# Transformer encoder layer with two attention branches, gated projections and MLP

A Trainium2 kernel in Tile, and a series of changes to it. Each change is traced through the code, then its result is given.

The kernel keeps its fp32 precision by splitting the operands of its dense products into a rounded high part, copied on `A`, and a low part, subtracted on `V` or `G`, and by summing three products per chunk in PSUM. Dense projections are Python generators joined by `chain`, whose `hooks` resume the `y_pages` generators at chosen steps, so that they interleave with attention work. Several large products run as seven block products over sums and differences of quadrants. Intermediate activations such as `qs_b`, `y_a`, `h1d` and `h2d` go through DRAM tiles, and SBUF tiles rotate through a fixed number of slots per tag. The framework derives the semaphores from tile accesses and slot reuse, and `tc.issue_after` adds order edges on one engine.

## The inputs

The reference program's inputs, by name, type and shape:

~~~text
x: float32 [1, 2048, 1024]
norm_mix: float32 [1, 1024]
w_in: float32 [1, 1024, 4352]
b_gate: float32 [1, 2048]
sink: float32 [1, 8]
rpb: float32 [1, 8, 15, 31]
w_proj_a: float32 [1, 512, 1024]
w_proj_b: float32 [1, 512, 1024]
w_out: float32 [1, 1024, 1024]
norm_mlp: float32 [1, 1024]
w_up: float32 [1, 1024, 4096]
w_down: float32 [1, 4096, 1024]
norm_final: float32 [1024]
~~~

## The kernel

This version passes the check below. Parts that the changes do not touch are left out, as marked.

~~~python
from contextlib import ExitStack, nullcontext
import concourse.bass as bass
import concourse.tile as tile
from concourse import mybir
from concourse.masks import make_identity
from concourse._compat import with_exitstack
F32 = mybir.dt.float32
F32R = mybir.dt.float32r
AF = mybir.ActivationFunctionType
ALU = mybir.AluOpType
PSUM = bass.MemoryType.PSUM
DRAM = bass.MemoryType.DRAM
D = 1024
S = 2048
HD = 64
AH = 8
BH = 8
FF = 4096
EPS = 1e-6
P = 128
KC = D // P
NB = 4
BT = 512
ROWS = 32
GW = 64
NEG = -1.0e30
A_Q = 32
A_K = A_Q + 256
O_QA, O_KA, O_VA, O_QB, O_KB, O_VB, O_GA, O_GB = 0, 512, 640, 768, 1280, 1792, 2304, 3328
B_R0 = [0, 4, 12, 20]
B_NR = [12, 16, 16, 12]
B_C0 = [0, 8, 24, 40]
B_W = [24, 32, 32, 24]
B_USE = [(0, 1), (0, 2), (0, 2), (1, 2), (1, 2), (2, 2), (2, 2), (3, 1)]
T_ROWS = 26
T_RO = 12
T_COFF = [8, 8, 8, 15]
T_W = [24, 32, 32, 24]
JT = [0, 1, 1, 2]
IT = [0, 1, 1, 2]
# ... lines 41 to 76 left out
def encoder_layer(ctx, tc, x, norm_mix, w_in, b_gate, sink, rpb, w_pa, w_pb, w_out,
                  norm_mlp, w_up, w_down, norm_final, dist_a, mask_b, out):
    nc = tc.nc
    V, A, G, PE, SY = nc.vector, nc.scalar, nc.gpsimd, nc.tensor, nc.sync
    def pool(name, side=None, space=None, stack=None):
# ... lines 82 to 86 left out
        return (stack or ctx).enter_context(tc.tile_pool(name=name, bufs=1, **kw))
    def pools(stack, side, tags, name):
        return {t: pool(f"{name}_{t}", side=side, stack=stack) for t in tags}
# ... lines 90 to 94 left out
    def psum(tag, bufs):
        n_ps[0] += 1
        return pps[tag].tile([P, 512], F32, tag=tag, bufs=bufs, name=f"{tag}_{n_ps[0]}")
    n_t = [0]
    def T(pl, shape, dt, tag, bufs):
        n_t[0] += 1
        pl = pl[tag] if isinstance(pl, dict) else pl
        return pl.tile(shape, dt, tag=tag, bufs=bufs, name=f"{tag}_{n_t[0]}")
    ident = cp.tile([P, P], F32, name="ident")
    make_identity(nc, ident)
    g_mix = cp.tile([P, KC], F32, name="g_mix")
    bg = cp.tile([P, 24], F32, name="bg")
    sink_t = cp.tile([P, AH], F32, name="sink_t")
    half = cr.tile([P, 2], F32, name="power")
# ... lines 109 to 111 left out
    warm = cp.tile([P, 1], F32, name="warm")
    G.memset(warm, 1.0)
    A.activation(warm, warm, AF.Square)
    def flipped(t):
        (step, n), _ = t.ap
        return bass.AP(t.tensor, t.offset + P - 1, [[step, n], [P, 4], [-16, 8], [-1, 16]])
    def bcast(ap1d, n):
        return bass.AP(ap1d.tensor, ap1d.offset, [[0, P], [1, n]])
    qs_a = [[dp.tile([P, 4, 8, P], F32, name=f"qs_a{g}{m}") for m in range(2)] for g in range(2)]
    ks_a = [dp.tile([2, P, S // 2], F32, name=f"ks_a{m}") for m in range(2)]
    vs_a = [dp.tile([2, P, 8, P], F32, name=f"vs_a{m}") for m in range(2)]
    qs_b = [dp.tile([2, P, 4, 4, P], F32, name=f"qs_b{t}") for t in range(4)]
    ks_b = [dp.tile([2, P, S], F32, name=f"ks_b{t}") for t in range(4)]
    vs_b = [dp.tile([4 * GW, 4, 512], F32, name=f"vs_b{t}") for t in range(4)]
    h1d = [dp.tile([D, BT], F32, name=f"h1d{b}") for b in range(2)]
    zg = [[dp.tile([2, D, BT], F32, name=f"zg{b}")] for b in range(NB)]
    y_a = [dp.tile([256, S], F32, name=f"y_a{g}") for g in range(2)]
    pa_d = [dp.tile([D, BT], F32, name=f"pa{b}") for b in range(NB)]
    y_b = [dp.tile([P, S], F32, name=f"y_b{t}") for t in range(4)]
    x2d = [dp.tile([BT, D], F32, name=f"x2d{b}") for b in range(NB)]
    tabs = [dp.tile([BH, T_ROWS * w], F32, name=f"tab{n}") for n, w in enumerate((24, 32, 24))]
    pending = []
    def put(dst, src):
        pending.append((dst, src))
    def flush(keep=0, queue=A):
        while len(pending) > keep:
            queue.dma_start(*pending.pop(0))
    def split_weights(raw, hl, eng):
        A.copy(hl[:, 0], raw)
        eng.tensor_tensor(out=hl[:, 1], in0=raw, in1=hl[:, 0].bitcast(F32), op=ALU.subtract)
    def slice_of(parts, eng=None):
        return split_slice(load_slice(parts), eng)
    def load_slice(parts):
        raw = T(wp, [P, KC, P], F32, "raw", 3)
        at = 0
        for ap, n in parts:
            SY.dma_start(raw[:, at : at + n, :], ap.rearrange("(k p) f -> p k f", p=P))
            at += n
        return raw
    def split_slice(raw, eng=None):
        hl = T(wp, [P, 2, KC, P], F32R, "whl", 2)
        split_weights(raw, hl, eng or G)
        return hl
    def cols(w, c, n=P):
        return w[:, c : c + n]
    def mm3(ps, lh, ll, rh, rl, first, last):
        PE.matmul(ps, lh, rh, start=first, stop=False)
        PE.matmul(ps, lh, rl, start=False, stop=False)
        return PE.matmul(ps, ll, rh, start=False, stop=last).ins
    def feature_tile(ps, hl, pages):
        for _ in feature_steps(ps, hl, pages):
            pass
# ... lines 164 to 174 left out
    def load_tile(pl, tag, bufs, rows):
        t = T(pl, [P, D], F32, tag, bufs)
        last_dma[0] = SY.dma_start(t, rows).ins
        return t
# ... lines 179 to 189 left out
    def rstd_of(pl, t, jp=None, mean=False):
# ... lines 191 to 202 left out
        return r
    def normalised(pl, tiles, jp=None, by_scalar=False):
        for t in tiles:
            if by_scalar:
                A.activation(t, t, AF.Copy, scale=rstd_of(pl, t, jp, True))
            else:
                V.tensor_scalar(t, t, rstd_of(pl, t, jp), float(D) ** 0.5, ALU.mult, ALU.mult)
    def turned_out(d, ht, tiles, g, gain=None, queue=None):
        hv = ht.rearrange("p (j t c) -> p t j c", j=8, t=4)
        for t in range(4):
            V.transpose(out=hv[:, t], in_=tiles[t][:, g * 256 : (g + 1) * 256].rearrange("p (j c) -> p j c", j=8))
        h3 = ht.rearrange("p (j x) -> p j x", j=8)
        if gain is not None:
            (step, n), _ = gain.ap
            gv = bass.AP(gain.tensor, gain.offset + 8 * g, [[step, n], [1, 8], [0, P]])
            V.tensor_tensor(out=h3, in0=h3, in1=gv, op=ALU.mult)
        dv = d.rearrange("(j i) (a x) -> a i j x", i=32, a=4)
        for a in range(4):
            (queue or SY).dma_start(dv[a][:, 8 * g : 8 * g + 8], h3[32 * a : 32 * a + 32])
    def turned_gain(t, norm):
        for a in range(4):
            SY.dma_start(t[32 * a : 32 * a + 32, 32:64], norm[0].rearrange("(j i) -> j i", i=32))
        V.transpose(out=t[:, 0:32], in_=t[:, 32:64])
        return t[:, 0:32]
    def by_token(c):
        return c.rearrange("p (t a c) -> p t a c", t=4, a=4)
    def by_place(c):
        return c.rearrange("p (a t c) -> p t a c", t=4, a=4)
    def turned(ps, tiles, k):
        for t in range(4):
            PE.transpose(ps[:, t * P : (t + 1) * P], tiles[t][:, k * P : (k + 1) * P], ident)
    def add(eng, out, a, b, op=ALU.add):
        return eng.tensor_tensor(out=out, in0=a, in1=b, op=op).ins
    casts, copied = [], [None]
    def split(src, hi, lo, eng):
        casts.append(A.copy(hi, src).ins)
        return eng.tensor_tensor(out=lo, in0=src, in1=hi.bitcast(F32), op=ALU.subtract).ins
    def mm3s(ps, lh, ll, rh, rl, first, last):
        PE.matmul(ps, lh, rh, start=first, stop=False, skip_group_check=True)
        PE.matmul(ps, lh, rl, start=False, stop=False, skip_group_check=True)
        PE.matmul(ps, ll, rh, start=False, stop=last, skip_group_check=True)
    def halves(t):
        return t[:, 0:2], t[:, 2:4]
    def ring(stack, tag, shape, dt, bufs, side="right"):
        pl = pool(f"r_{tag}", side=side, stack=stack)
        return lambda: T(pl, shape, dt, tag, bufs)
    PAGE = [P, 4, BT]
# ... lines 250 to 257 left out
    def zbank(pl, bufs=1):
        n_ps[0] += 1
        return pl.tile([P, 512], F32, tag="b", bufs=bufs, name=f"zb_{n_ps[0]}")
# ... lines 261 to 275 left out
        def __missing__(self, tag):
            return self
        def tile(self, *a, **k):
            return zbank(tpool, 2)
# ... lines 280 to 292 left out
    ORDER = (1, 2, 5, 6, 7, 4, 3)
    def in_weights(c, w):
        return [row_half(c, w, p) for p in range(2)]
    def left_parts(src, w, eng):
        hl = in_whl()[:, :, :, 0:w]
        last_part[0] = split(src, hl[:, 0], hl[:, 1], eng)
        return hl
    last_part, last_low = [None], [None]
    def in_left(ws, w, skip=(), behind=None):
        a11, a21 = ws[0][:, :, 0:w], ws[0][:, :, w : 2 * w]
        a12, a22 = ws[1][:, :, 0:w], ws[1][:, :, w : 2 * w]
        def parts(src, eng):
            return left_parts(src, w, eng)
        s1, s2 = None, None
# ... lines 307 to 365 left out
    def is_v(col):
        return col == O_VA or O_VB <= col < O_GA
# ... lines 368 to 428 left out
    def scaled(out, ps, k):
        A.activation(out, ps, AF.Copy, scale=g_mix[:, k : k + 1])
    def scaled_less(out, ps, k, t):
        return V.scalar_tensor_tensor(out=out, in0=ps, scalar=g_mix[:, k : k + 1], in1=t, op0=ALU.mult,
                                      op1=ALU.subtract)
    QUADS = [(O_KA, P), (O_QA, 256), (O_QB, 256), (O_KB, 256), (O_VB, 256)]
    QUADS += [(O_GA + n * BT, 256) for n in range(4)]
    LATE = QUADS[len(QUADS) - 4 :]
    def row_half(c, w, p):
        t = kvw() if w == P else in_raw()
        SY.dma_start(t, w_in[0][p * BT : (p + 1) * BT, c : c + 2 * w].rearrange("(k p) f -> p k f", p=P))
        return t
# ... lines 441 to 473 left out
    def operands2():
        while True:
            yield ops2.pop(0)
# ... lines 477 to 487 left out
    for n in (5, 3, 6):
        right[n] = (in_page[n](), in_page[n]())
    def page_parts(n, t, eng):
        for s, h, l in zip(halves(t), *map(halves, right[n])):
            split(s, h, l, eng)
# ... lines 493 to 577 left out
    def h_pages(b):
        hi, lo = [], []
        for p in range(2):
            h, l = (T(hpl[2 * (b - 2) + p], PAGE, F32R, "hT", 2) for _ in range(2))
            for n, (hh, ll) in enumerate(zip(halves(h), halves(l))):
                raw = T(wp, [P, KC, P], F32, "raw", 3).rearrange("p (k a) c -> p k (a c)", k=2)
                r = p * BT + n * 256
                SY.dma_start(raw, h1d[b - 2][r : r + 256, :].rearrange("(k p) t -> p k t", p=P))
                for k in range(2):
                    gain = g_mix[:, p * 4 + n * 2 + k : p * 4 + n * 2 + k + 1]
                    A.activation(hh[:, k], raw[:, k], AF.Copy, scale=gain)
                    V.scalar_tensor_tensor(out=ll[:, k], in0=raw[:, k], scalar=gain, in1=hh[:, k].bitcast(F32),
                                           op0=ALU.mult, op1=ALU.subtract)
            hi.append(h)
            lo.append(l)
        hp[b] = hi, lo
    h_pages(2)
    def qk_tile(col, scale, tiled=False):
        raw = load_slice([(cols(w_in[0], col), KC)])
        yield
        hl = split_slice(raw, V if col == O_KA else G)
        yield
        for b in (2, 3):
            ps = psum("mm", 2)
            yield from feature_steps(ps, hl, hp[b])
            out = qk_parts(col, b, ps, T(wp, [P, 2, BT], F32, "z", 3))
            def store(out=out):
                for dst, t in out:
                    SY.dma_start(dst, t)
            if col < O_QB:
                store()
            else:
                owed.append(store)
            yield
    def v_tile(col):
        raw = load_slice([(cols(w_in[0], col), KC)])
        yield
        hl = split_slice(raw, V if col == O_VA else G)
        yield
        for b in (2, 3):
            ps = psum("mm", 2)
            yield from feature_steps(ps, hl, hp[b])
            vt = T(wp, [P, 2, BT], F32, "z", 3)[:, 0]
            A.copy(vt, ps)
            def finish(b=b, vt=vt):
                out = v_parts(col, b, vt, psum("mm", 2), T(wp, [P, 2, BT], F32, "z", 3).rearrange("p a b -> p (a b)"))
                for dst, t in out:
                    SY.dma_start(dst, t)
            owed.append(finish)
            yield
    bias_a = [None] * 2
    head_of = T(ap_, [P, 4], F32, "byhead", 1)
# ... lines 630 to 635 left out
    def make_bias_a(g):
        t = T(ap_, [P, A_K], F32, f"biasa{g}", 1)
        SY.dma_start(t, dist_a)
        G.tensor_scalar(t, t, slope[:, g : g + 1], 1.0, ALU.mult, ALU.mult)
        bias_a[g] = t
    began, shares = [], []
# ... lines 642 to 657 left out
    def behind_parts():
        both = ExitStack()
        for ins in (cast[0], low[0]):
            both.enter_context(tc.issue_after(ins))
        return both
    def in_turn():
        return tc.issue_after(issued[0]) if issued[0] else nullcontext()
    class Unit:
        def __init__(self, g, i):
            self.g, self.i = g, i
            self.c0, self.c1 = (1 if i == 0 else 0), (2 if i == 15 else 3)
            self.span = [(max(u * A_Q, self.c0 * P), min(u * A_Q + A_K, self.c1 * P)) for u in range(4)]
        def load(self):
            self.by_head = T(ap_, [P, 4, P], F32, "qraw", 3)
            self.s = sas[len(began) % 4]
            began.append(SY.dma_start(self.by_head, qs_a[self.g][self.i // 8][:, :, self.i % 8]).ins)
        def order(self):
            self.q = T(ap_, [P, 4, 4, A_Q], F32R, "qa", 2)
            G.tensor_copy(out=self.q.rearrange("p u h q -> p h u q"),
                          in_=self.by_head.rearrange("p h (u q) -> p h u q", u=4))
# ... lines 678 to 765 left out
        def product(self, kind, todo):
# ... lines 767 to 780 left out
            by_u = po.rearrange("p (u h q) -> p h u q", u=4, h=4)
            A.copy(t4, by_u[64:128])
            V.tensor_tensor(out=t4, in0=by_u[0:64], in1=t4, op=ALU.add)
            flush(queue=SY)
            put(y_a[g].rearrange("(h d) t -> d h t", d=64)[:, :, i * P : (i + 1) * P],
                t.rearrange("d (h q) -> d h q", h=4))
    def chain(gens, hooks):
        for k, g in enumerate(gens):
            if k + 2 < len(gens):
                next(gens[k + 2])
            if 0 < k < len(gens) - 1:
                next(gens[k + 1])
            for n, step in enumerate(g):
                if (k, n) in hooks:
                    next(hooks[k, n])
                yield step
    ya_pages = {}
    def y_pages(b):
        raws = [T(bp, [P, 2, BT], F32, "yst", 2) for _ in range(2)]
        for c in range(4):
            SY.dma_start(raws[c // 2][:, c % 2], y_a[c // 2][(c % 2) * P : (c % 2 + 1) * P, b * BT : (b + 1) * BT])
        yield
        h, l = ya_pages[b] = [T(hpl[2 + b % 2], PAGE, F32R, "hT", 2) for _ in range(2)]
        for c in range(4):
            split(raws[c // 2][:, c % 2], h[:, c], l[:, c], V)
        yield
    def proj_pair(m, n):
        raw = T(wp, [P, KC, P], F32, "raw", 3)
        SY.dma_start(raw.rearrange("p (k a) c -> p k (a c)", a=2),
                     w_pa[0][:, n * 256 : (n + 1) * 256].rearrange("(k p) c -> p k c", p=P))
        yield
        hl = split_slice(raw).rearrange("p z (k a) c -> p z k (a c)", a=2)
        yield
        for b in (2 * m, 2 * m + 1):
            yh, yl = ya_pages[b]
            for f in (2 * n, 2 * n + 1):
                ps = psum("mm", 2)
                at = slice(f % 2 * P, (f % 2 + 1) * P)
                both = T(wp, [P, 2, BT], F32, "z", 3)
                z = both[:, 0]
                if b < 2:
                    SY.dma_start(both[:, 1], zg[b][0][0, f * P : (f + 1) * P, :])
                for c in range(4):
                    issued[0] = mm3(ps, hl[:, 0, c, at], hl[:, 1, c, at], yh[:, c], yl[:, c], c == 0, c == 3)
                    if owed and c == (1 if m + n == b % 2 == f % 2 == 0 else 2):
                        owed.pop()()
                    if c < 3:
                        yield "step"
                if b < 2:
                    V.tensor_tensor(out=z, in0=ps, in1=both[:, 1], op=ALU.mult)
                else:
                    A.copy(z, ps)
                owed.append(lambda b=b, f=f, z=z: SY.dma_start(pa_d[b][f * P : (f + 1) * P, :], z))
                yield
    dense = [qk_tile(O_KA, 1.0), v_tile(O_VA)]
    dense += [qk_tile(O_QA + t * P, 0.125) for t in range(4)]
    for t in range(4):
        dense.append(qk_tile(O_KB + t * P, 0.125))
        dense.append(qk_tile(O_QB + t * P, 1.0, tiled=True))
        dense.append(v_tile(O_VB + t * P))
    first = len(dense)
    dense += [proj_pair(m, n) for m in range(2) for n in range(4)]
    blocks = [y_pages(b) for b in range(NB)]
    hooks = {(first - 2, 0): blocks[0], (first - 1, 11): blocks[0], (first, 0): blocks[1], (first, 4): blocks[1],
             (first + 1, 8): blocks[2], (first + 3, 8): blocks[2], (first + 4, 0): blocks[3], (first + 4, 4): blocks[3]}
    for n in (0, 0, 1):
        next(dense[n])
    h_pages(3)
    next(dense[1])
    fill = chain(dense, hooks)
    make_bias_a(1)
    for g in (1, 0):
        load_kv(g, 0)
    units = [Unit(g, i) for g in (1, 0) for i in range(7)] + [Unit(g, i) for g in range(2) for i in range(7, 16)]
    AHEAD, PLAIN, SCORE, STEP = 3, 24 * KC, 0.27, 0.68
    FIRST = {(0, 2): 16, (1, 0): 17, (1, 2): 18, (2, 0): 20, (2, 2): 22, (3, 0): 24}
    def prepare(n):
        if n + 2 < len(units):
            units[n + 2].load()
        if n + 1 < len(units):
            units[n + 1].order()
# ... lines 862 to 952 left out
    class Near:
        def __init__(self, n, h, j):
            self.n, self.h, self.j = n, h, j
            self.w, self.jt = B_W[j], JT[j]
        def load(self, bias):
            self.k, self.bias = kbs[self.h], bias if self.j == 2 else make_bias_b(self.h, self.jt)
            return self.bias
        def load_q(self, both=False):
            self.q = T(bp, [P, 2, 4, P], F32R, f"qb{self.n % 3}", 1)
            SY.dma_start(self.q[:, 0].bitcast(F32), qs_b[self.h // 2][self.h % 2][:, :, self.j])
            for a in (0, 64) if both else ():
                SY.dma_start(self.q[a : a + 64, 1].bitcast(F32), qs_b[self.h // 2][self.h % 2][64 - a : 128 - a, :, self.j])
        def swap(self):
            q = self.q
            for a in (0, 64):
                V.tensor_copy(out=q[a : a + 64, 1], in_=q[64 - a : 128 - a, 0].bitcast(F32))
        def load_v(self):
            w, e = self.w, self.h % 2
            self.v = T(bp, [P, 8, P], F32R, f"vb{self.n % 3}", 1)
            SY.dma_start(self.v[: 4 * w].rearrange("p (b c) d -> p b (c d)", b=4).bitcast(F32),
                         vs_b[self.h // 2][4 * B_C0[self.j] : 4 * (B_C0[self.j] + w), :, e * 256 : e * 256 + 256])
# ... lines 974 to 996 left out
        def weigh(self, us):
# ... lines 998 to 1008 left out
            for i in range(4):
                n = B_NR[i] * w
                last_share[0] = G.tensor_scalar(s[i][:, :n], s[i][:, :n], ri[:, i : i + 1], 1.0, ALU.mult, ALU.mult).ins
        def turn(self, pair):
            w, kp = self.w, 4 * self.w
            pt = psum("pt", 2)
# ... lines 1015 to 1032 left out
            return ph, pl, pieces
        def product(self, pair, ph, pl, pieces):
            kp = 4 * self.w
            if pair == 0:
# ... lines 1037 to 1039 left out
            def one(x, c, i0, ni, o, z, src):
                issued[0] = PE.matmul(po[:, i0 * P : (i0 + ni) * P], self.v[:kp, c, :], src[:kp, o : o + ni * P],
                                      start=pair == x == z == 0, stop=(c == 7 and z == 1), skip_group_check=True).ins
# ... lines 1043 to 1070 left out
    def leave():
        while leaving:
            with behind_parts_b():
                leaving.pop(0).leave()
    def behind_parts_b():
        both = ExitStack()
        for ins in last_parts[0]:
            both.enter_context(tc.issue_after(ins))
        return both
# ... lines 1080 to 1153 left out
        def __init__(self, tag):
            self.tag = tag
        def tile(self, *a, **k):
            return psum(self.tag, 2)
# ... lines 1158 to 1164 left out
    def in_whl():
        n_left[0] += 1
        return whl1() if n_left[0] % 3 == 0 else T(wp, [P, 2, KC, P], F32R, "whl", 2).rearrange("p z (k a) c -> p z k (a c)", a=2)
    right = {1: (hp[2][0][0], hp[2][1][0]), 2: (hp[2][0][1], hp[2][1][1])}
    def behind_last():
        both = ExitStack()
        for ins in last_parts[0]:
            both.enter_context(tc.issue_after(ins))
        return both
    def rows_of(j, p, k):
        return h1d[j][(4 * p + k) * P : (4 * p + k + 1) * P, :]
    def part(n, k, t):
        split(t, right[n][0][:, k], right[n][1][:, k], V)
    def late_pages():
        lows = []
# ... lines 1180 to 1182 left out
        for k, lo in enumerate(lows):
            for j in range(2):
                SY.dma_start(lo[:, j * BT : (j + 1) * BT], rows_of(j, 0, k))
        right[5] = gpage[5](), gpage[5]()
        for k, lo in enumerate(lows):
            b11, b12 = lo[:, 0:BT], lo[:, BT:D]
            A.activation(lo, lo, AF.Copy, scale=g_mix[:, k : k + 1])
            add(V, b11, b12, b11, ALU.subtract)
            part(5, k, b11)
        yield
        for n in (6, 7):
            right[n] = gpage[n](), gpage[n]()
        def late(j, k):
            t = T(wp, [P, KC, P], F32, "raw", 3).rearrange("p a b -> p (a b)")[:, 0:BT]
            SY.dma_start(t, rows_of(j, 1, k))
            return t, g_mix[:, 4 + k : 5 + k]
        def less(n, k, o, a, gain, t):
            V.scalar_tensor_tensor(out=o, in0=a, scalar=gain, in1=t, op0=ALU.mult, op1=ALU.subtract)
            part(n, k, o)
        for k, lo in enumerate(lows):
            t1, b12 = lo[:, 0:BT], lo[:, BT:D]
            b22, gain = late(1, k)
            less(6, k, t1, b22, gain, t1)
            less(7, k, b12, b22, gain, b12)
        yield
        right[4] = gpage[4](), gpage[4]()
        for k, lo in enumerate(lows):
            b21, gain = late(0, k)
            less(4, k, b21, b21, gain, lo[:, 0:BT])
        right[3] = [T(hpl[3], PAGE, F32R, "hT", 2) for _ in range(2)]
        for k in range(4):
            b22, gain = late(1, k)
            h, l = right[3][0][:, k], right[3][1][:, k]
            A.activation(h, b22, AF.Copy, scale=gain)
            V.scalar_tensor_tensor(out=l, in0=b22, scalar=gain, in1=h.bitcast(F32), op0=ALU.mult, op1=ALU.subtract)
    first_block[0] = 2
    wo = []
    def load_wo(n):
        t = T(hpl[n // 2], PAGE, F32R, "hT", 2).rearrange("p (z a) c -> p z (a c)", z=2)
        raw = T(p4x, [P, D], F32, "xr", 5) if n > 3 else T(wp, [P, KC, P], F32, "raw", 3).rearrange("p a b -> p (a b)")
        SY.dma_start(raw, w_out[0][n * P : (n + 1) * P, :])
        A.copy(t[:, 0], raw)
        V.tensor_tensor(out=t[:, 1], in0=raw, in1=t[:, 0].bitcast(F32), op=ALU.subtract)
        wo.append(t)
# ... lines 1227 to 1236 left out
    for _ in fill:
        pass
    while owed:
        owed.pop()()
    next(pages, None)
    for q in range(len(LATE)):
        if q:
            lf = list(in_left(ws, 256))
        if q + 1 < len(LATE):
            ws = in_weights(*LATE[q + 1])
        for n, _ in zip(ORDER, in_quad(*LATE[q], iter(lf), right, yb_, zb_, xb)):
            if q == len(LATE) - 1 and n == 2:
                for k in range(4):
                    load_wo(k)
    s_g.close()
    s_pg = ExitStack()
    p4 = pools(s_pg, "right", ("pa", "page", "yraw", "z", "ht"), "m")
    def load_y(b):
        h = T(p4, [P, 4, BT], F32R, "page", 2)
        l = T(p4, [P, 4, BT], F32R, "page", 2)
        for c in range(4):
            raw = T(p4, [P, BT], F32, "yraw", 6)
            last_dma[0] = SY.dma_start(raw, y_b[c][:, b * BT : (b + 1) * BT]).ins
            hc, lc = (t[:, c].rearrange("p (r j c) -> p j r c", r=8, j=4) for t in (h, l))
            raw = flipped(raw)
            with behind_last() if b == 0 else nullcontext():
                A.copy(hc, raw)
                V.tensor_tensor(out=lc, in0=raw, in1=hc.bitcast(F32), op=ALU.subtract)
        return h, l
    parts_a = {}
    def part_a(b, f):
        y = parts_a[b, f] = T(p4, [P, BT], F32, "pa", 8)
        SY.dma_start(y, pa_d[b][f * P : (f + 1) * P, :])
        if b >= 2:
            g = T(p4, [P, BT], F32, "z", 4)
            SY.dma_start(g, zg[b][0][0, f * P : (f + 1) * P, :])
            A.activation(g, g, AF.Sigmoid, bias=bg[:, f : f + 1])
            V.tensor_tensor(out=y, in0=y, in1=g, op=ALU.mult)
    def slice_b(f):
        raw = T(wp, [P, KC, P], F32, "raw", 3)
        SY.dma_start(raw.rearrange("p (k a) c -> p k (a c)", a=2),
                     w_pb[0][:, f * P : (f + 2) * P].rearrange("(k p) c -> p k c", p=P))
        return split_slice(raw, V).rearrange("p z (k a) c -> p z k (a c)", a=2)
    for f in range(8):
        part_a(0, f)
    first_y = load_y(0)
    first_load = last_dma[0]
    h2d = [dp.tile([D, BT], F32, name=f"h2d{b}") for b in range(NB)]
# ... lines 1285 to 1294 left out
        def tile(self, *a, **k):
            return psum("av", 1)
    def x2_tiles(pl, tag, bufs, b):
        return [load_tile(pl, tag, bufs, x2d[b][t * P : (t + 1) * P]) for t in range(4)]
    pms = []
    n_b = [0]
    def bank():
        n_b[0] += 1
        return pms[(n_b[0] - 1) % 8].tile([P, 512], F32, tag="b", bufs=1, name=f"b_{n_b[0]}")
    ats = [None] + [[dp.tile([P, 2, BT], F32, name=f"at{n}_{k}") for k in range(16)] for n in range(1, 8)]
    s_up = ExitStack()
    up_page, up_rings = {}, {}
    def up_homes(*tags):
        made = {}
        for t in tags:
# ... lines 1310 to 1313 left out
            if t[:2] == "bh":
                up_page[int(t[2])] = made[t]
        up_rings.update(made)
    n_whl = [0]
    def up_whl():
        n_whl[0] += 1
        return (up_rings["whla"] if n_whl[0] % 3 == 1 else up_rings["whlb"])()
    def up_weights(q):
        ws = []
        for p in range(2):
            w = up_rings["raw"]()
            SY.dma_start(w, w_up[0][p * BT : (p + 1) * BT, q * BT : (q + 1) * BT].rearrange("(k p) f -> p k f", p=P))
            ws.append(w)
        return ws
    def up_left(ws, behind=None):
        a11, a21 = ws[0][:, :, 0:256], ws[0][:, :, 256:512]
        a12, a22 = ws[1][:, :, 0:256], ws[1][:, :, 256:512]
        out = {}
        def parts(src, eng):
            hl = up_whl()
            split(src, hl[:, 0], hl[:, 1], eng)
            return hl
        with tc.issue_after(behind) if behind else nullcontext():
            out[1] = parts(a11, V)
        s1 = up_rings["S"]()
        with tc.issue_after(behind) if behind else nullcontext():
            add(V, s1, a21, a22)
        out[5] = parts(s1, V)
        add(V, a21, a11, a21, ALU.subtract)
        s2 = up_rings["S"]()
        add(V, s2, a22, a21, ALU.subtract)
        out[6] = parts(s2, V)
        out[2] = parts(a12, V)
        out[7] = parts(a21, V)
        out[4] = parts(a22, V)
        add(V, a12, a12, s2, ALU.subtract)
        out[3] = parts(a12, V)
        return out
    h2s_d = {n: dp.tile([BT, BT], F32, name=f"h2sum{n}") for n in (5, 6, 7, 4)}
    h2p_d = {n: [dp.tile([BT, BT], F32, name=f"h2part{n}{z}") for z in range(2)] for n in (1, 5)}
    stored = [None]
    def parts_ahead(n):
        src = h2d[2] if n == 1 else h2s_d[n]
        for k in range(4):
            lo, hi = up_rings["chunk"](), up_rings["chunk"]()
            with tc.issue_after(stored[0]) if k == 0 and stored[0] else nullcontext():
                SY.dma_start(lo, src[k * P : (k + 1) * P, :])
            yield
            A.copy(hi.bitcast(F32R), lo)
            V.tensor_tensor(out=lo.bitcast(F32R), in0=lo, in1=hi, op=ALU.subtract)
            for z, t in enumerate((hi, lo)):
                SY.dma_start(h2p_d[n][z][k * P : (k + 1) * P, :], t)
    def with_gain(t, k):
        A.activation(t, t, AF.Copy, scale=g_mlp[:, k : k + 1])
    def ahead(k):
        b = {}
        for j, p in ((0, 0), (1, 0), (1, 1), (0, 1)):
            b[p, j] = up_rings["chunk"]()
            with tc.issue_after(stored[0]):
                SY.dma_start(b[p, j], h2d[2 + j][p * BT + k * P : p * BT + (k + 1) * P, :])
        t1, t3, t2, t4 = b[0, 0], b[0, 1], b[1, 1], b[1, 0]
        for n, out, x, y in ((5, t1, t3, t1), (7, t3, t2, t3), (6, t2, t2, t1), (4, t4, t4, t2)):
            yield
            if n == 5:
                for p in range(2):
                    with_gain(b[p, 1], p * 4 + k)
            add(V, out, x, y, ALU.subtract)
            SY.dma_start(h2s_d[n][k * P : (k + 1) * P, :], out)
    page_done = [None]
    def up_right(m):
        right = {}
        def block(b, j, p):
            SY.dma_start(b, h2d[2 * m + j][p * BT : (p + 1) * BT, :].rearrange("(k p) t -> p k t", p=P))
            return b
        def parts(n, src):
            hi, lo = up_page[n](), up_page[n]()
            for s, h, l in zip(halves(src), halves(hi), halves(lo)):
                last = split(s, h, l, V)
            right[n] = (hi, lo)
            page_done[0] = last
        def less(out, a, c):
            for o, x, y in zip(halves(out), halves(a), halves(c)):
                add(V, o, x, y, ALU.subtract)
        def made(n):
            b = up_rings["raw"]()
            SY.dma_start(b, h2s_d[n].rearrange("(k p) t -> p k t", p=P))
            return b
        def loaded(n):
            right[n] = up_page[n](), up_page[n]()
            for t, d in zip(right[n], h2p_d[n]):
                SY.dma_start(t.bitcast(F32), d.rearrange("(k p) t -> p k t", p=P))
        if m:
            yield
            loaded(1)
            loaded(5)
            parts(6, made(6))
            yield right
            parts(2, block(up_rings["raw"](), 0, 1))
            parts(7, made(7))
            parts(4, made(4))
            b22 = block(up_rings["rb"](), 1, 1)
            for k in range(4):
                with_gain(b22[:, k], 4 + k)
            parts(3, b22)
            return
        b11 = block(up_rings["raw"](), 0, 0)
        yield
        b12 = block(up_rings["raw"](), 1, 0)
        t = up_rings["raw"]()
        less(t, b12, b11)
        parts(1, b11)
        parts(5, t)
        yield
        b22 = block(up_rings["raw"](), 1, 1)
        less(b12, b22, b12)
        less(t, b22, t)
        yield
        parts(6, t)
        yield right
        b21 = block(up_rings["rb"](), 0, 1)
        parts(2, b21)
        parts(7, b12)
        less(b21, b21, t)
# ... lines 1437 to 1444 left out
    def up_quad(m, q, lf, right, spread):
        x, y, z = [None] * 2, [None] * 2, [None] * 2
        c1, u2, c11, c22 = [None] * 2, [None] * 2, [None] * 2, [None] * 2
        def plus(out, ps, c):
            return add(V, by_token(out), by_place(ps), by_token(c))
        def keep(n, a, c):
            stored[0] = SY.dma_start(ats[n][2 * q + a][:, m], c).ins
        for n in (1, 5, 6, 2, 7, 4, 3):
            hl, (rh, rl) = lf[n], right[n]
            last = None
            for a in range(2):
                if n == 1:
                    x[a] = bank()
                elif n == 5:
                    z[a] = bank()
                elif n == 6:
                    y[a] = bank()
                ps = {1: x, 2: x, 5: z, 3: z, 6: y, 7: y, 4: y}[n][a]
                at = slice(a * P, (a + 1) * P)
                for k in range(4):
                    mm3s(ps, hl[:, 0, k, at], hl[:, 1, k, at], rh[:, k], rl[:, k], k == 0 and n in (1, 5, 6), k == 3)
                if n == 1:
                    c1[a] = up_rings["c"]()
                    A.copy(by_token(c1[a]), by_place(ps))
                elif n == 6:
                    u2[a] = up_rings["c"]()
                    last = plus(u2[a], ps, c1[a])
                elif n == 2:
                    c11[a] = up_rings["c"]()
                    squared(c11[a], ps)
                    keep(1, a, c11[a])
                elif n == 7:
                    c22[a] = up_rings["c"]()
                    plus(c22[a], ps, c1[a])
                    last = plus(c22[a], z[a], c22[a])
                    squared(c22[a])
                    keep(4, a, c22[a])
                elif n == 4:
                    last = plus(c1[a], ps, c1[a])
                    squared(c1[a])
                    keep(2, a, c1[a])
                elif n == 3:
                    a11, a12, a21, a22 = c11[a], c1[a], u2[a], c22[a]
                    last = plus(a21, ps, a21)
                    squared(a21)
                    add(V, a22, a21, a22)
# ... lines 1491 to 1496 left out
                    keep(3, a, a12)
            if last:
                with tc.issue_after(last):
                    next(spread, None)
    started = []
    def up_start():
        up_homes("raw", "whla", "whlb", "bh1", "bh5", "S")
        rights = up_right(0)
        next(rights)
        ws = up_weights(0)
        next(rights)
        started.extend((rights, up_left(ws)))
        next(rights)
    next_y, hls = first_y, {0: [slice_b(0), slice_b(2)]}
    gates, pair, tiles = {}, [None], None
    def load_gate(b, f):
        if f % 2 == 0:
            pair[0] = T(wp, [P, 2, BT], F32, "z", 3)
        g = gates[b, f] = pair[0][:, f % 2]
        SY.dma_start(g, zg[b][0][1, f * P : (f + 1) * P, :])
    for f in range(2):
        load_gate(0, f)
    for n in range(4, 8):
        load_wo(n)
    for b in range(NB):
        yh, yl = next_y
        mh = T(p4x, [P, KC, BT], F32R, "mh", 1)
        ml = T(p4x, [P, KC, BT], F32R, "ml", 1)
        for f in range(8):
            hl = hls[b][f // 2]
            at = slice(f % 2 * P, (f % 2 + 1) * P)
            ps = psum(("mm", "s")[f % 2], 2)
            for c in range(4):
                mm3(ps, hl[:, 0, c, at], hl[:, 1, c, at], yh[:, c], yl[:, c], c == 0, c == 3)
            if f % 2 and f < 4:
                hls[b].append(slice_b(f + 3))
            if (b, f) not in gates:
                load_gate(b, f)
            if b and f % 2 == 0:
                turned_out(h2d[b - 1], T(p4, [P, 2 * BT], F32, "ht", 3), tiles, f // 2, gain)
            g, both = gates[b, f], parts_a[b, f]
            with tc.issue_after(last_exp[0]):
                A.activation(g, g, AF.Sigmoid, bias=bg[:, 8 + f : 9 + f])
            V.tensor_tensor(out=g, in0=ps, in1=g, op=ALU.mult)
            V.tensor_tensor(out=both, in0=both, in1=g, op=ALU.add)
            A.copy(mh[:, f], both)
            V.tensor_tensor(out=ml[:, f], in0=both, in1=mh[:, f].bitcast(F32), op=ALU.subtract)
        if b == NB - 1:
            s_pg.close()
            s_w.close()
            up_start()
        tiles = []
        for t in range(4):
            row0 = b * BT + t * P
            xt = load_tile(p4x, "xr", 5, xf[row0 : row0 + P])
            for c in range(2):
                xc = xt[:, c * BT : (c + 1) * BT]
                ps = psum("pt", 2)
                for k in range(KC):
                    mm3(ps, mh[:, k, t * P : (t + 1) * P], ml[:, k, t * P : (t + 1) * P],
                        wo[k][:, 0, c * BT : (c + 1) * BT], wo[k][:, 1, c * BT : (c + 1) * BT], k == 0, k == KC - 1)
                V.tensor_tensor(out=xc, in0=ps, in1=xc, op=ALU.add)
            flush()
            put(x2d[b][t * P : (t + 1) * P], xt)
            tiles.append(xt)
            if b < NB - 1:
                if t == 0:
                    next_y = load_y(b + 1)
                for f in (2 * t, 2 * t + 1):
# ... lines 1566 to 1569 left out
                        load_gate(b + 1, f)
        flush()
        normalised(p4x, tiles, Unused())
    s_ml.close()
    up_homes("bh6")
    rights, lf = started
    right = next(rights)
    h2 = T(p4x, [P, KC, BT], F32R, "mh", 1).bitcast(F32)
    for g in range(4):
        with tc.issue_after(page_done[0]):
            turned_out(h2d[NB - 1], h2[:, 2 * g : 2 * g + 2].rearrange("p k x -> p (k x)"), tiles, g)
    s_wo.close()
    s_h.close()
    s_pp.close()
    pms.extend(pool(f"pm{i}", space=PSUM) for i in range(8))
    up_homes("bh3", "bh2", "chunk", "rb", "c", "bh7", "bh4")
    for m in range(2):
        if m:
            right = next(rights)
# ... lines 1589 to 1591 left out
        for q in range(8):
            lf = up_left(ws, page_done[0] if m == 0 and q == 1 else None) if q else lf
            if m == 0 and q == 6:
                rights = up_right(1)
# ... lines 1596 to 1617 left out
    X, Y, Z, W = ([r() for _ in range(8)] for r in rows)
    SY.dma_start(gf, bcast(norm_final, D))
    G.tensor_scalar(gf, gf, float(D) ** 0.5, 1.0, ALU.mult, ALU.mult)
    def left(n, k, part=None):
        raw, hl = da(), dah()
        use = slice(0, 2) if part is None else slice(part, part + 1)
# ... lines 1624 to 1626 left out
    def w_block(k, p, j):
        f = 4 * (k // 2) + 2 * p + k % 2
        w = dw()
        SY.dma_start(w, w_down[0][f * P : (f + 1) * P, j * BT : (j + 1) * BT])
        return w
    t2 = [None] * 16
    def make_t2(k):
        b11, b12, b22 = w_block(k, 0, 0), w_block(k, 0, 1), w_block(k, 1, 1)
        t2[k] = t2_()
        add(V, b12, b22, b12, ALU.subtract)
        add(V, t2[k], b12, b11)
# ... lines 1638 to 1646 left out
    def right_(n, k):
        hl = dwh()
        split(right_raw(n, k), hl[:, 0], hl[:, 1], V)
        return hl
    def row_of(i, t):
        return (t // 4) * 1024 + i * BT + (t % 4) * P
    def add_x2(c, i, j, t):
        r = row_of(i, t)
        xt = x2_()
        SY.dma_start(xt, x2d[r // BT][r % BT : r % BT + P, j * BT : (j + 1) * BT])
        add(V, c, c, xt)
    sums = {}
    def squares(c, i, j, t):
        if (i, t) not in sums:
            sums[i, t] = st_()
        junk = junk_()
        return A.activation(junk, c, AF.Square, accum_out=sums[i, t][:, j : j + 1]).ins
# ... lines 1664 to 1673 left out
        def scale_early():
            A.activation(c[early], c[early], AF.Copy, scale=r)
            (A if i and t == 7 else SY).dma_start(o[:, early * BT : (early + 1) * BT], c[early])
# ... lines 1677 to 1680 left out
    def early(c, i, t):
        j = i
        squares(c, i, j, t)
        add(V, c, c, gf[:, j * BT : (j + 1) * BT], ALU.mult)
# ... lines 1685 to 1727 left out
            def products(t, k):
                at = slice((t % 4) * P, (t % 4 + 1) * P)
                mm3s(banks[t], lf[:, 0, t // 4, at], lf[:, 1, t // 4, at], rt[:, 0], rt[:, 1], k == 0 and not loaded, k == 15)
# ... lines 1731 to 1755 left out
_INS = ["x", "norm_mix", "w_in", "b_gate", "sink", "rpb", "w_proj_a", "w_proj_b", "w_out",
        "norm_mlp", "w_up", "w_down", "norm_final"]
_OUTS = [((1, 2048, 1024), "float32")]
def kernel(**inputs):
# ... lines 1760 to 1768 left out
    for name, a in named:
        arrays[f"in_{name}_dram"] = a
        args.append(nc.dram_tensor(f"in_{name}_dram", a.shape, _mybir.dt.from_np(a.dtype), kind="ExternalInput").ap())
    for i, (shape, dtype) in enumerate(_OUTS):
        dt = _mybir.dt.from_np(_np.dtype(dtype))
        args.append(nc.dram_tensor(f"out_{i}_dram", shape, dt, kind="ExternalOutput").ap())
# ... lines 1775 to 1780 left out
~~~

## The check

Each version is built for the chip and then run in the instruction-level simulator with its race detector on. The run must end, and the outputs must be finite and agree with the reference within bounds. A version can fail by a data race (a PSUM bank conflict among them), a semaphore race, a deadlock, NaN or inf, wrong values, a read of memory that it has not written, or a refusal by the build. The simulator fills memory that was never written with NaN and refuses most reads of bytes that still belong to an earlier tile. Tile gives a tile its slot at its first write; tiles of one tag take their slots in the order in which the code first writes them, while other ready work may be reordered; a deadlock over slots is found when the kernel is built.

## Change 1, to the kernel above

~~~diff
--- before.py
+++ after.py
@@ -1192,13 +1192,15 @@
         yield
         for n in (6, 7):
             right[n] = gpage[n](), gpage[n]()
+        raws = [None]
         def late(j, k):
-            t = T(wp, [P, KC, P], F32, "raw", 3).rearrange("p a b -> p (a b)")[:, 0:BT]
-            SY.dma_start(t, rows_of(j, 1, k))
-            return t, g_mix[:, 4 + k : 5 + k]
+            if k % 2 == 0:
+                t = raws[0] = T(wp, [P, KC, P], F32, "raw", 3).rearrange("p (a b) c -> p a (b c)", a=2)
+                SY.dma_start(t, h1d[j][(4 + k) * P : (6 + k) * P, :].rearrange("(a p) t -> p a t", p=P))
+            return raws[0][:, k % 2], g_mix[:, 4 + k : 5 + k]
         def less(n, k, o, a, gain, t):
             V.scalar_tensor_tensor(out=o, in0=a, scalar=gain, in1=t, op0=ALU.mult, op1=ALU.subtract)
-            part(n, k, o)
+            split(o, right[n][0][:, k], right[n][1][:, k], G if n == 4 else V)
         for k, lo in enumerate(lows):
             t1, b12 = lo[:, 0:BT], lo[:, BT:D]
             b22, gain = late(1, k)
@@ -1255,7 +1257,7 @@
         h = T(p4, [P, 4, BT], F32R, "page", 2)
         l = T(p4, [P, 4, BT], F32R, "page", 2)
         for c in range(4):
-            raw = T(p4, [P, BT], F32, "yraw", 6)
+            raw = T(p4, [P, BT], F32, "yraw", 4)
             last_dma[0] = SY.dma_start(raw, y_b[c][:, b * BT : (b + 1) * BT]).ins
             hc, lc = (t[:, c].rearrange("p (r j c) -> p j r c", r=8, j=4) for t in (h, l))
             raw = flipped(raw)
@@ -1325,6 +1327,7 @@
             SY.dma_start(w, w_up[0][p * BT : (p + 1) * BT, q * BT : (q + 1) * BT].rearrange("(k p) f -> p k f", p=P))
             ws.append(w)
         return ws
+    last_up = []
     def up_left(ws, behind=None):
         a11, a21 = ws[0][:, :, 0:256], ws[0][:, :, 256:512]
         a12, a22 = ws[1][:, :, 0:256], ws[1][:, :, 256:512]
~~~

The change loads `h1d` rows for `late` two at a time into one `raw` tile, splits page 4's low part on `G`, cuts `yraw` from six buffers to four and adds an unused list `last_up`. Two things are to be checked: whether each `raws[0][:, k % 2]` holds the rows that `late(j, k)` stands for until its last reader, and whether `load_y` can proceed with four `yraw` slots.

Each loop over `late` keeps `j` fixed and counts `k` up from 0 without a `yield`, so `k` = 0 and 2 load and 1 and 3 reuse. The load takes rows `(4 + k) * P` to `(6 + k) * P`, and `"(a p) t -> p a t"` puts the first 128 in `[:, 0]` and the next 128 in `[:, 1]`. `rows_of(j, 1, k)` starts at row `(4 + k) * P`, so each half holds its own rows. The next `raw` load of the loop is traced after the odd `k`'s readers, and `less(4, ...)` overwrites only its own half. The subtraction on `G` touches SBUF alone; the Trainium skill's page "PSUM — Partial Sum Buffer" bars GpSimd from PSUM only.

One `load_y` call fills four `yraw` tiles and traces both readers of each, `A.copy` and the subtraction, before the next. These write `h` and `l`, whose two `page` slots are freed by the preceding block's `mm3` products, traced before `load_y(b + 1)`. A fifth `yraw` load therefore waits only for earlier work, and four slots suffice. Creating `last_up` issues no instruction.

Verdict: it passes the check.

Result: the version passed the check.

## Change 2, to the kernel above

This one passes the check and is taken as given; a later change starts from it.

~~~diff
--- before.py
+++ after.py
@@ -803,7 +803,7 @@
         h, l = ya_pages[b] = [T(hpl[2 + b % 2], PAGE, F32R, "hT", 2) for _ in range(2)]
         for c in range(4):
             split(raws[c // 2][:, c % 2], h[:, c], l[:, c], V)
-        yield
+            yield
     def proj_pair(m, n):
         raw = T(wp, [P, KC, P], F32, "raw", 3)
         SY.dma_start(raw.rearrange("p (k a) c -> p k (a c)", a=2),
@@ -841,8 +841,10 @@
     first = len(dense)
     dense += [proj_pair(m, n) for m in range(2) for n in range(4)]
     blocks = [y_pages(b) for b in range(NB)]
-    hooks = {(first - 2, 0): blocks[0], (first - 1, 11): blocks[0], (first, 0): blocks[1], (first, 4): blocks[1],
-             (first + 1, 8): blocks[2], (first + 3, 8): blocks[2], (first + 4, 0): blocks[3], (first + 4, 4): blocks[3]}
+    hooks = {(first - 2, 0): blocks[0], (first, 0): blocks[1], (first + 1, 8): blocks[2], (first + 4, 0): blocks[3]}
+    for c in range(4):
+        hooks.update({(first - 1, 12 + c): blocks[0], (first, 1 + 2 * c): blocks[1],
+                      (first + 3, 8 + 2 * c): blocks[2], (first + 4, 1 + 2 * c): blocks[3]})
     for n in (0, 0, 1):
         next(dense[n])
     h_pages(3)
@@ -1255,7 +1257,7 @@
         h = T(p4, [P, 4, BT], F32R, "page", 2)
         l = T(p4, [P, 4, BT], F32R, "page", 2)
         for c in range(4):
-            raw = T(p4, [P, BT], F32, "yraw", 6)
+            raw = T(p4, [P, BT], F32, "yraw", 4)
             last_dma[0] = SY.dma_start(raw, y_b[c][:, b * BT : (b + 1) * BT]).ins
             hc, lc = (t[:, c].rearrange("p (r j c) -> p j r c", r=8, j=4) for t in (h, l))
             raw = flipped(raw)
@@ -1325,6 +1327,7 @@
             SY.dma_start(w, w_up[0][p * BT : (p + 1) * BT, q * BT : (q + 1) * BT].rearrange("(k p) f -> p k f", p=P))
             ws.append(w)
         return ws
+    last_up = []
     def up_left(ws, behind=None):
         a11, a21 = ws[0][:, :, 0:256], ws[0][:, :, 256:512]
         a12, a22 = ws[1][:, :, 0:256], ws[1][:, :, 256:512]
~~~

## Change 3, to the kernel above

~~~diff
--- before.py
+++ after.py
@@ -1325,13 +1325,16 @@
             SY.dma_start(w, w_up[0][p * BT : (p + 1) * BT, q * BT : (q + 1) * BT].rearrange("(k p) f -> p k f", p=P))
             ws.append(w)
         return ws
+    last_up = [None]
     def up_left(ws, behind=None):
         a11, a21 = ws[0][:, :, 0:256], ws[0][:, :, 256:512]
         a12, a22 = ws[1][:, :, 0:256], ws[1][:, :, 256:512]
         out = {}
         def parts(src, eng):
             hl = up_whl()
-            split(src, hl[:, 0], hl[:, 1], eng)
+            last = split(src, hl[:, 0], hl[:, 1], eng)
+            if len(out) == 3:
+                last_up[0] = last
             return hl
         with tc.issue_after(behind) if behind else nullcontext():
             out[1] = parts(a11, V)
@@ -1576,7 +1579,7 @@
     right = next(rights)
     h2 = T(p4x, [P, KC, BT], F32R, "mh", 1).bitcast(F32)
     for g in range(4):
-        with tc.issue_after(page_done[0]):
+        with tc.issue_after(last_up[0]):
             turned_out(h2d[NB - 1], h2[:, 2 * g : 2 * g + 2].rearrange("p k x -> p (k x)"), tiles, g)
     s_wo.close()
     s_h.close()
~~~

The change records in `last_up[0]` the low-part instruction of `up_left`'s fourth split and queues the last `turned_out` calls behind it instead of behind `page_done[0]`. Two things are to be checked: whether `last_up[0]` holds a Vector instruction traced before those `turned_out` calls, and whether Vector work ordered around the writes of `h2` leaves no cycle of waits over the `mh`, `whla`, `whlb` and page slots.

`parts` runs before its result enters `out`, so `len(out)` is 3 in the call for `out[2]`, after 1, 5 and 6. With `V` as `eng`, `split` returns its `V.tensor_tensor`. `up_start` traces that call in block `NB - 1`, ahead of its rows, and the final `turned_out` calls follow. The edge therefore starts at an existing Vector instruction, and the 16 transposes queue behind it.

Calls 1, 4 and 7 of `up_whl` go to `whla`. Even with a single slot there, the only slot the fourth split waits for is that of the first split's tile, read by the `n == 1` products of the first `up_quad`. Those need that tile, `right[1]`, made in `up_start` from `h2d[0]`, and two banks opened after `s_pp.close()`. The row sums that read the older PSUM tiles are traced before the transposes, and none reads `h2`.

`h2` takes the one `mh` slot after block 3's row products have read its former tile. `whlb` is not on this path. Row products, `n == 1` products, fourth split and transposes form a chain that does not close.

Verdict: it passes the check.

Result: the version passed the check.

## Change 4, on top of change 2

This one passes the check and is taken as given; some later changes start from it.

~~~diff
--- before.py
+++ after.py
@@ -822,7 +822,7 @@
                     SY.dma_start(both[:, 1], zg[b][0][0, f * P : (f + 1) * P, :])
                 for c in range(4):
                     issued[0] = mm3(ps, hl[:, 0, c, at], hl[:, 1, c, at], yh[:, c], yl[:, c], c == 0, c == 3)
-                    if owed and c == (1 if m + n == b % 2 == f % 2 == 0 else 2):
+                    if owed and c == 2:
                         owed.pop()()
                     if c < 3:
                         yield "step"
@@ -838,6 +838,7 @@
         dense.append(qk_tile(O_KB + t * P, 0.125))
         dense.append(qk_tile(O_QB + t * P, 1.0, tiled=True))
         dense.append(v_tile(O_VB + t * P))
+    dense[-2:] = dense[:-3:-1]
     first = len(dense)
     dense += [proj_pair(m, n) for m in range(2) for n in range(4)]
     blocks = [y_pages(b) for b in range(NB)]
@@ -1362,8 +1363,14 @@
             with tc.issue_after(stored[0]) if k == 0 and stored[0] else nullcontext():
                 SY.dma_start(lo, src[k * P : (k + 1) * P, :])
             yield
-            A.copy(hi.bitcast(F32R), lo)
-            V.tensor_tensor(out=lo.bitcast(F32R), in0=lo, in1=hi, op=ALU.subtract)
+            if n == 1:
+                scale = g_mlp[:, k : k + 1]
+                A.activation(hi.bitcast(F32R), lo, AF.Copy, scale=scale)
+                V.scalar_tensor_tensor(out=lo.bitcast(F32R), in0=lo, scalar=scale, in1=hi, op0=ALU.mult,
+                                       op1=ALU.subtract)
+            else:
+                A.copy(hi.bitcast(F32R), lo)
+                V.tensor_tensor(out=lo.bitcast(F32R), in0=lo, in1=hi, op=ALU.subtract)
             for z, t in enumerate((hi, lo)):
                 SY.dma_start(h2p_d[n][z][k * P : (k + 1) * P, :], t)
     def with_gain(t, k):
@@ -1379,7 +1386,8 @@
             yield
             if n == 5:
                 for p in range(2):
-                    with_gain(b[p, 1], p * 4 + k)
+                    for j in range(2):
+                        with_gain(b[p, j], p * 4 + k)
             add(V, out, x, y, ALU.subtract)
             SY.dma_start(h2s_d[n][k * P : (k + 1) * P, :], out)
     page_done = [None]
@@ -1411,7 +1419,10 @@
             loaded(5)
             parts(6, made(6))
             yield right
-            parts(2, block(up_rings["raw"](), 0, 1))
+            b21 = block(up_rings["raw"](), 0, 1)
+            for k in range(4):
+                with_gain(b21[:, k], 4 + k)
+            parts(2, b21)
             parts(7, made(7))
             parts(4, made(4))
             b22 = block(up_rings["rb"](), 1, 1)
@@ -1464,8 +1475,9 @@
                     y[a] = bank()
                 ps = {1: x, 2: x, 5: z, 3: z, 6: y, 7: y, 4: y}[n][a]
                 at = slice(a * P, (a + 1) * P)
-                for k in range(4):
-                    mm3s(ps, hl[:, 0, k, at], hl[:, 1, k, at], rh[:, k], rl[:, k], k == 0 and n in (1, 5, 6), k == 3)
+                with tc.issue_after(rows_done[0]) if (m, q, n) == (0, 0, 1) else nullcontext():
+                    for k in range(4):
+                        mm3s(ps, hl[:, 0, k, at], hl[:, 1, k, at], rh[:, k], rl[:, k], k == 0 and n in (1, 5, 6), k == 3)
                 if n == 1:
                     c1[a] = up_rings["c"]()
                     A.copy(by_token(c1[a]), by_place(ps))
@@ -1511,7 +1523,7 @@
         started.extend((rights, up_left(ws)))
         next(rights)
     next_y, hls = first_y, {0: [slice_b(0), slice_b(2)]}
-    gates, pair, tiles = {}, [None], None
+    gates, pair, tiles, rows_done = {}, [None], None, [None] * 2
     def load_gate(b, f):
         if f % 2 == 0:
             pair[0] = T(wp, [P, 2, BT], F32, "z", 3)
@@ -1536,7 +1548,7 @@
             if (b, f) not in gates:
                 load_gate(b, f)
             if b and f % 2 == 0:
-                turned_out(h2d[b - 1], T(p4, [P, 2 * BT], F32, "ht", 3), tiles, f // 2, gain)
+                turned_out(h2d[b - 1], T(p4, [P, 2 * BT], F32, "ht", 4), tiles, f // 2, gain if b < NB - 1 else None)
             g, both = gates[b, f], parts_a[b, f]
             with tc.issue_after(last_exp[0]):
                 A.activation(g, g, AF.Sigmoid, bias=bg[:, 8 + f : 9 + f])
@@ -1556,7 +1568,7 @@
                 xc = xt[:, c * BT : (c + 1) * BT]
                 ps = psum("pt", 2)
                 for k in range(KC):
-                    mm3(ps, mh[:, k, t * P : (t + 1) * P], ml[:, k, t * P : (t + 1) * P],
+                    rows_done[t // 3] = mm3(ps, mh[:, k, t * P : (t + 1) * P], ml[:, k, t * P : (t + 1) * P],
                         wo[k][:, 0, c * BT : (c + 1) * BT], wo[k][:, 1, c * BT : (c + 1) * BT], k == 0, k == KC - 1)
                 V.tensor_tensor(out=xc, in0=ps, in1=xc, op=ALU.add)
             flush()
~~~

## Change 5, to the kernel above

~~~diff
--- before.py
+++ after.py
@@ -803,7 +803,7 @@
         h, l = ya_pages[b] = [T(hpl[2 + b % 2], PAGE, F32R, "hT", 2) for _ in range(2)]
         for c in range(4):
             split(raws[c // 2][:, c % 2], h[:, c], l[:, c], V)
-        yield
+            yield
     def proj_pair(m, n):
         raw = T(wp, [P, KC, P], F32, "raw", 3)
         SY.dma_start(raw.rearrange("p (k a) c -> p k (a c)", a=2),
~~~

The change moves the second `yield` of `y_pages` inside its loop, so that the generator pauses after each of the four chunk splits. Two things are to be checked: whether the `next` calls that `hooks` makes on each of `blocks` carry it through all four splits before `proj_pair` reads `ya_pages[b]`, and whether the two `yst` slots have been read in full before the next block's loads reuse them.

`hooks` names each of `blocks` twice; for block 0 the entries are `(first - 2, 0)` and `(first - 1, 11)`. The first `next` issues the four loads and stops at the first `yield`. The second takes `h` and `l`, binds `ya_pages[0]`, splits `c` = 0 and stops at the `yield` now inside the loop. Chunks 1, 2 and 3 would need three more calls.

`proj_pair(0, 0)` then takes `yh, yl = ya_pages[0]` and runs `mm3` for four chunks. At `c` = 0 the data is there; at `c` = 1 the matmul reads `yh[:, 1]`, which was never written. The page is an `hT` tile of `hpl[2]`, a pool with two slots that held `h` and `l` of `h_pages(3)` for `p` = 0. Those bytes still belong to the earlier page, so the simulator refuses the read; a chip would multiply by stale activations.

The `yst` slots do no harm: `raws[0]` is read by the one traced split alone, and the next block's load is ordered behind it. The break is at the unsplit `hT` chunks.

Verdict: it reads memory that it has not written, or goes out of bounds.

Result: the version read memory that it had not written, or went out of bounds.

~~~text
RuntimeError: Attempt to read data for sbuf tensor hT_991_8337 (id: 994) accessed memory that's potentially conflicting with
  - hT_303_3033 (line 102, id: 306)
~~~

## Change 6, to the kernel above

~~~diff
--- before.py
+++ after.py
@@ -1408,7 +1408,10 @@
             loaded(5)
             parts(6, made(6))
             yield right
-            parts(2, block(up_rings["raw"](), 0, 1))
+            b21 = block(up_rings["raw"](), 0, 1)
+            for k in range(4):
+                with_gain(b21[:, k], 4 + k)
+            parts(2, b21)
             parts(7, made(7))
             parts(4, made(4))
             b22 = block(up_rings["rb"](), 1, 1)
~~~

The change names the block that `up_right(1)` loads for page 2 `b21` and multiplies it in place by `g_mlp` through `with_gain` before the split. Two things are to be checked: whether the values of `h2d[2]` in page 2 carry the norm gain exactly once, and whether page 2 is scaled alike with pages 4, 6 and 7, which come from the sums in `h2s_d`.

`turned_out(h2d[b - 1], ..., gain)` runs for `b` = 1, 2 and 3, so `h2d[0]` to `h2d[2]` are stored with the gain; only the final calls, for `h2d[NB - 1]`, omit it. In `up_right(1)`, `block(up_rings["raw"](), 0, 1)` reads `h2d[2]`, rows 512 to 1023. The new loop multiplies its four chunks by columns 4 to 7 of `g_mlp`, so page 2 carries the gain twice.

`ahead` applies `with_gain` to `b[p, 1]` alone, the blocks of `h2d[3]`, before the first sum. Both operands of every `h2s_d` sum thus carry the gain once, and so do pages 4, 6 and 7. Page 1 comes from `h2d[2]` unscaled further, and `b22` of `h2d[3]` is scaled once. Page 2 stands alone.

In `up_quad`, products 1 and 2 accumulate in `x[a]`, and `c11` is formed from that sum. Its second term is weighted by the square of the gain wherever the gain is not 1. Nothing is unordered or unwritten; the output rows of block 2, tokens 1024 to 1535, are finite and wrong.

Verdict: it gives wrong values.

Result: the version gave wrong values.

~~~text
output 0 (1, 2048, 1024): relative error 4.818e-01 (under 2e-2 is asked for); farthest at (0, 1099, 161): 29.960311889648438 for -9.214850425720215
~~~

## Change 7, on top of change 4

~~~diff
--- before.py
+++ after.py
@@ -1335,7 +1335,8 @@
         out = {}
         def parts(src, eng):
             hl = up_whl()
-            split(src, hl[:, 0], hl[:, 1], eng)
+            last = split(src, hl[:, 0], hl[:, 1], eng)
+            last_up.append(last)
             return hl
         with tc.issue_after(behind) if behind else nullcontext():
             out[1] = parts(a11, V)
@@ -1363,14 +1364,8 @@
             with tc.issue_after(stored[0]) if k == 0 and stored[0] else nullcontext():
                 SY.dma_start(lo, src[k * P : (k + 1) * P, :])
             yield
-            if n == 1:
-                scale = g_mlp[:, k : k + 1]
-                A.activation(hi.bitcast(F32R), lo, AF.Copy, scale=scale)
-                V.scalar_tensor_tensor(out=lo.bitcast(F32R), in0=lo, scalar=scale, in1=hi, op0=ALU.mult,
-                                       op1=ALU.subtract)
-            else:
-                A.copy(hi.bitcast(F32R), lo)
-                V.tensor_tensor(out=lo.bitcast(F32R), in0=lo, in1=hi, op=ALU.subtract)
+            A.copy(hi.bitcast(F32R), lo)
+            V.tensor_tensor(out=lo.bitcast(F32R), in0=lo, in1=hi, op=ALU.subtract)
             for z, t in enumerate((hi, lo)):
                 SY.dma_start(h2p_d[n][z][k * P : (k + 1) * P, :], t)
     def with_gain(t, k):
@@ -1386,8 +1381,7 @@
             yield
             if n == 5:
                 for p in range(2):
-                    for j in range(2):
-                        with_gain(b[p, j], p * 4 + k)
+                    with_gain(b[p, 1], p * 4 + k)
             add(V, out, x, y, ALU.subtract)
             SY.dma_start(h2s_d[n][k * P : (k + 1) * P, :], out)
     page_done = [None]
~~~

The change appends each `up_left` split to `last_up`, takes the gain out of `parts_ahead(1)` and limits `with_gain` in `ahead` to the blocks with `j` equal to 1. Two things are to be checked: whether every page built from `h2d[2]`, which `turned_out` stores without gain, receives the gain once, and whether both operands of each `h2s_d` sum are scaled alike.

In the version it starts from, `turned_out` gets `None` as its gain at `b` = 3, so `h2d[2]` is stored bare and each reader must scale it. `parts_ahead(1)` reads `h2d[2]`, rows 0 to 511, and now splits it with a plain `A.copy` and subtraction. `loaded(1)` brings those parts in as page 1, which therefore never gets the gain. Page 2 still does: `b21` goes through `with_gain` in `up_right`.

`ahead` now scales `b[0, 1]` and `b[1, 1]` only. Sum 5 is `t3` minus `t1`, a scaled block minus a bare one. Sum 6 subtracts sum 5 from a scaled block, and sum 4 subtracts sum 6 from the bare `t4`. Only sum 7, of two `h2d[3]` blocks, is scaled alike.

In `up_quad` products 1 and 2 share `x[a]`, so `c11` adds a term without the gain to one with it. The seven products combine blocks that disagree in scale, and block 2's rows come out finite but wrong. Appending to `last_up` changes no instruction.

Verdict: it gives wrong values.

Result: the version gave wrong values.

~~~text
output 0 (1, 2048, 1024): relative error 4.800e-01 (under 2e-2 is asked for); farthest at (0, 1099, 161): 29.53287124633789 for -9.214850425720215
~~~

## Change 8, to the kernel above

~~~diff
--- before.py
+++ after.py
@@ -612,7 +612,7 @@
     def v_tile(col):
         raw = load_slice([(cols(w_in[0], col), KC)])
         yield
-        hl = split_slice(raw, V if col == O_VA else G)
+        hl = split_slice(raw, G)
         yield
         for b in (2, 3):
             ps = psum("mm", 2)
@@ -794,16 +794,28 @@
                 if (k, n) in hooks:
                     next(hooks[k, n])
                 yield step
-    ya_pages = {}
+    ya_pages, zs, last_z = {}, {}, [None]
     def y_pages(b):
         raws = [T(bp, [P, 2, BT], F32, "yst", 2) for _ in range(2)]
-        for c in range(4):
-            SY.dma_start(raws[c // 2][:, c % 2], y_a[c // 2][(c % 2) * P : (c % 2 + 1) * P, b * BT : (b + 1) * BT])
+        for raw, y in zip(raws, y_a):
+            SY.dma_start(raw, y[:, b * BT : (b + 1) * BT].rearrange("(a p) t -> p a t", p=P))
         yield
         h, l = ya_pages[b] = [T(hpl[2 + b % 2], PAGE, F32R, "hT", 2) for _ in range(2)]
         for c in range(4):
-            split(raws[c // 2][:, c % 2], h[:, c], l[:, c], V)
-        yield
+            with tc.issue_after(last_z[0]) if last_z[0] else nullcontext():
+                split(raws[c // 2][:, c % 2], h[:, c], l[:, c], V)
+            yield
+    def pairs_of(d, n):
+        return d[n * 256 : (n + 1) * 256, :].rearrange("(a p) t -> p a t", p=P)
+    def z_tiles():
+        for m in range(2):
+            for n in range(4):
+                for b in (2 * m, 2 * m + 1):
+                    z = zs[n, b] = T(wp, [P, 2, BT], F32, "z", 3)
+                    if b < 2:
+                        SY.dma_start(z, pairs_of(zg[b][0][0], n))
+                    yield
+    z_ahead = z_tiles()
     def proj_pair(m, n):
         raw = T(wp, [P, KC, P], F32, "raw", 3)
         SY.dma_start(raw.rearrange("p (k a) c -> p k (a c)", a=2),
~~~

The change splits every `v_tile` slice on `G`, loads each `yst` tile with one DMA, makes `y_pages` yield after each chunk's split and defines a `z_tiles` generator. Two things are to be checked: whether the existing `hooks` advance each block through all four splits before `proj_pair` reads `ya_pages[b]`, and whether the rearranged DMA puts each `y_a` row where `raws[c // 2][:, c % 2]` expects it.

The `yield` after `split` now sits inside the `c` loop, so finishing a block takes five `next` calls: one for the loads and four for the chunks. `hooks` still lists two entries per block, `(first - 2, 0)` and `(first - 1, 11)` for block 0. Its second call binds `ya_pages[0]`, splits chunk 0 and pauses.

The loads are right. `y_a[g]` has 256 rows, and `"(a p) t -> p a t"` puts row `a * 128 + p` at `[p, a]`; chunk `c` reads `raws[c // 2][:, c % 2]`, the same rows. `last_z[0]` is `None` at its binding, which selects `nullcontext`, and calling `z_tiles()` only creates a generator.

The fault is met in `proj_pair(0, 0)`, at block 0, `c` = 1. The matmul reads `yh[:, 1]` of an `hT` tile in which only chunk 0 was written. That slot of `hpl[2]` last held a page of `h_pages(3)`, and the other chunks' bytes still belong to it. The simulator refuses the read, where a chip would use the stale page.

Verdict: it reads memory that it has not written, or goes out of bounds.

Result: the version read memory that it had not written, or went out of bounds.

~~~text
RuntimeError: Attempt to read data for sbuf tensor hT_991_8335 (id: 994) accessed memory that's potentially conflicting with
  - hT_303_3033 (line 102, id: 306)
~~~

## Change 9, on top of change 4

~~~diff
--- before.py
+++ after.py
@@ -842,10 +842,8 @@
     first = len(dense)
     dense += [proj_pair(m, n) for m in range(2) for n in range(4)]
     blocks = [y_pages(b) for b in range(NB)]
-    hooks = {(first - 2, 0): blocks[0], (first, 0): blocks[1], (first + 1, 8): blocks[2], (first + 4, 0): blocks[3]}
-    for c in range(4):
-        hooks.update({(first - 1, 12 + c): blocks[0], (first, 1 + 2 * c): blocks[1],
-                      (first + 3, 8 + 2 * c): blocks[2], (first + 4, 1 + 2 * c): blocks[3]})
+    hooks = {(first - 2, 0): blocks[0], (first - 1, 11): blocks[0], (first, 0): blocks[1], (first, 4): blocks[1],
+             (first + 1, 8): blocks[2], (first + 3, 8): blocks[2], (first + 4, 0): blocks[3], (first + 4, 4): blocks[3]}
     for n in (0, 0, 1):
         next(dense[n])
     h_pages(3)
@@ -1335,7 +1333,8 @@
         out = {}
         def parts(src, eng):
             hl = up_whl()
-            split(src, hl[:, 0], hl[:, 1], eng)
+            last = split(src, hl[:, 0], hl[:, 1], eng)
+            last_up.append(last)
             return hl
         with tc.issue_after(behind) if behind else nullcontext():
             out[1] = parts(a11, V)
~~~

The change replaces the per-chunk `hooks` with two entries for each block and appends each `up_left` split's instruction to `last_up`. Two things are to be checked: whether two `next` calls on each of `blocks` take `y_pages` through every split that `proj_pair` reads, and whether the entry at `(first - 1, 11)` comes after the last matmul traced on the `hT` page whose slot it takes.

In the version it starts from, `y_pages` yields once after its loads and once after every split, which makes five `next` calls per block. The new `hooks` hold two entries for each. For block 0, `(first - 2, 0)` issues the loads, and `(first - 1, 11)` takes `h` and `l`, binds `ya_pages[0]` and splits `c` = 0. Chunks 1 to 3 stay unsplit.

The entry at `(first - 1, 11)` is not too early. `dense[first - 1]` is now a `qk_tile` instead of a `v_tile`, but both run `for b in (2, 3)` with one `feature_steps` and one `yield`, so step 11 falls on the same chunk as in the passing kernel at the top, which takes the page there.

`proj_pair(0, 0)` reads the page for `b` = 0. Its `c` = 0 products are sound; at `c` = 1 it reads `yh[:, 1]`, whose bytes in `hpl[2]` still belong to the earlier `h_pages(3)` tile. The simulator stops at that read, and a chip would compute with old activations. The `last_up` appends issue nothing.

Verdict: it reads memory that it has not written, or goes out of bounds.

Result: the version read memory that it had not written, or went out of bounds.

~~~text
RuntimeError: Attempt to read data for sbuf tensor hT_992_8344 (id: 995) accessed memory that's potentially conflicting with
  - hT_303_3033 (line 102, id: 306)
~~~
